# A change to a kernel

A Trainium2 kernel in raw Bass. Each change is traced through the code before it is run; then its result is given, and at the end why.

## The inputs

From the reference program:

~~~python
D_MODEL = 1024
BATCH = 1
SEQ = 256
DEPTH = 1
EPS = 1e-6
POOL_WINDOWS = (2, 4, 8, 16)
N_POOL_GROUPS = len(POOL_WINDOWS)
POOL_WIDTH = D_MODEL // 2
POOL_GC = POOL_WIDTH // N_POOL_GROUPS
HEAD_DIM = 64
N_Q_HEADS = (D_MODEL // 2) // HEAD_DIM
N_KV_HEADS = 2
GROUP = N_Q_HEADS // N_KV_HEADS
ATTN_WIDTH = N_Q_HEADS * HEAD_DIM
KV_WIDTH = N_KV_HEADS * HEAD_DIM
WINDOW = 128
BLOCK = 128
NEG_INF = -1e30
ROPE_THETA = 500000.0
ROT_DIM = HEAD_DIM // 4
N_BRANCHES = 2
GATE_WIDTH = N_BRANCHES * D_MODEL
IN_SPLITS = (POOL_WIDTH, POOL_WIDTH + ATTN_WIDTH, POOL_WIDTH + ATTN_WIDTH + KV_WIDTH,
             POOL_WIDTH + ATTN_WIDTH + 2 * KV_WIDTH)
IN_WIDTH = POOL_WIDTH + ATTN_WIDTH + 2 * KV_WIDTH + GATE_WIDTH
D_FF = 4 * D_MODEL
DEPTH_2 = 2
GRID_W = 64
CTX_LEN = 256
N_MIXERS = 3
FFN_HIDDEN = -(-8 * D_MODEL // (3 * 256)) * 256
CONV_WIDTH = 3
MLA_HEADS = D_MODEL // 64
MLA_Q_LORA = 3 * D_MODEL // 4
MLA_KV_LORA = D_MODEL // 4
MLA_NOPE = 64
MLA_ROPE = 32
def setup_inputs(seed=0):
    out = dict(first_inputs(seed))
    for name, value in second_inputs(seed + 1).items():
        if name != "x":
            out[name + "_2"] = value
    return out
def setup_inputs(seed=0):
    import zlib
    import numpy as np
    out = dict(_drawn_inputs(seed))
    spreads = {}
    factors = {'b_in': 3.151,
     'attn_sinks': 4.764,
     'ctx_2': 24.871,
     'norm_mix_g_2': 6.808,
     'norm_ffn_g_2': 64.0,
     'conv_b_2': 64.0,
     'mla_q_norm_g_2': 64.0,
     'mla_w_q_up_2': 10.459,
     'mla_kv_norm_g_2': 64.0,
     'mla_qn_nope_g_2': 64.0,
     'mla_qn_rope_g_2': 64.0,
     'mla_kn_nope_g_2': 64.0,
     'mla_kn_rope_g_2': 64.0,
     'c_ctx_2': 3.572,
     'mla_w_in_2': 2.849,
     'mla_w_kv_up_2': 2.822,
     'mla_w_out_2': 2.831}
    for name, (base, spread) in spreads.items():
        noise = np.random.default_rng([zlib.crc32(name.encode()), seed]).standard_normal(out[name].shape)
        drawn = base * np.exp(spread * noise) if base else spread * noise
        out[name] = jnp.asarray(drawn.astype(out[name].dtype))
    for name, factor in factors.items():
        out[name] = (out[name] * factor).astype(out[name].dtype)
    return out
~~~

## The kernel

This version passes the check below. Parts that the changes do not touch are left out, as marked.

~~~python
import contextlib
from collections import Counter
import concourse.bass as bass
import numpy as np
from concourse import mybir
P = 128
D = 1024
KT = D // P
SEQ = 256
NT = SEQ // P
CHUNK = 4096
COLS = 512
EPS = 1e-6
ALIGN = 512
POOL_WINDOWS = (2, 4, 8, 16)
POOL = 512
HEADS = 8
HD = 64
KVH = 2
IN_W = 3328
Q0, K0, V0, G0 = POOL, POOL + HEADS * HD, POOL + HEADS * HD + KVH * HD, POOL + HEADS * HD + 2 * KVH * HD
# ... lines 22 to 24 left out
GH = 4
NOPE, ROPE, VD = 64, 32, 64
QK = NOPE + ROPE
# ... lines 28 to 31 left out
SECTIONS = (
    ("w_in", 2, 4096), ("w_kv", 1, 2048), ("w_gates", 4, 4096), ("w_branch", 4, 4096), ("w_out", 2, 4096), ("mod_scale", 2, 4096),
    ("mlp", 24, 4096), ("mod_gate0", 2, 4096), ("conv_in", 8, 3072), ("conv_out", 2, 4096),
# ... lines 35 to 37 left out
    ("ffn1", 16, 4096), ("ffn1_half", 1, 2048),
)
def _stream():
    def weight(section, i, width=CHUNK):
        return (section, i, width, False)
# ... lines 43 to 51 stand in the diff
        out += [weight("conv_in", f, 3072)] + first[f:f + 1]
    out += [weight("conv_out", 0), weight("conv_out", 1)]
    out += [weight("ffn0_first", 0), mod("mod_gate1", 0), weight("ffn0_half", 0, 2048), mod("mod_gate1", 1)]
    second = [mod("mlp", 13), mod("mlp", 15), mod("mlp", 19), mod("mlp", 21)] + [mod("ffn0", 4 * i + 1) for i in range(4)]
    second += [mod("mod_gate2", 0), mod("mod_gate2", 1), mod("mod_gate3", 0), mod("mod_gate3_half", 0)]
    for i in range(4):
        for j, at in enumerate((0, 2, 3)):
            out += [weight("ffn0", 4 * i + at), second[3 * i + j]]
    out += [weight("ffn0", i) for i in (16, 17, 18)] + [weight("mla_in", i, KT * MLA_W) for i in (2, 0, 1)]
    out += [weight("mla_kv", 0, KVT * COLS), weight("mla_q", 0, QKT * GH * QK)]
    for g in range(1, MH // GH):
        out += [weight("mla_q", g, QKT * GH * QK), weight("mla_kv", g, KVT * COLS)]
    out += [weight("mla_out", 0), weight("mla_out", 1)] + [weight("ffn1", i) for i in range(16)] + [weight("ffn1_half", 0, 2048)]
    return out
STREAM = _stream()
# ... lines 67 to 73 stand in the diff
COL_NAMES = (("g_mix", KT), ("g_mlp", KT), ("pool_scale", 4), ("norm_mix", 2 * KT), ("norm_ffn", 2 * KT),
             ("q_norm", QKT), ("kv_norm", KVT), ("conv_k0", KT), ("conv_k1", KT), ("conv_k2", KT), ("conv_b", KT),
             ("cond", 2 * KT), ("mod_b", 64))
COL, _at = {}, 0
# ... lines 78 to 95 left out
        self.n, self.turn, self.per = Counter(), None, {}
    def at(self, name, back=0):
        value = self.n[name] - back
        assert value >= 0, name
        if self.turn is not None and self.per.get(name):
            assert value > 0, name
            return self.turn * self.per[name] + value
        return value
    def step(self, name, k=1):
        self.n[name] += k
        return self.at(name)
# ... lines 107 to 115 left out
        self.turn, self.per = None, {}
def build(nc, a, out):
# ... lines 118 to 120 left out
    def at(name, shape, offset, dtype=f32):
        return nc.alloc_sbuf_tensor_at(name, shape, dtype, offset=base + offset)
    K = 1024
    raw = at("raw", [P, 2, CHUNK], 0)
    w_hi = at("w_hi", [P, 2, CHUNK], 32 * K, f32r)
    w_lo = at("w_lo", [P, 2, CHUNK], 64 * K, f32r)
    x = at("x", [P, NT, D], 96 * K)
    ACT0 = 104 * K
    act_parts = at("act_parts", [P, 2, 2, KT, SEQ], ACT0, f32r)
    act_hi, act_lo = act_parts[:, 0, :, :, :], act_parts[:, 1, :, :, :]
    XN0 = 136 * K
    xn = at("xn", [P, 2, D], XN0)
# ... lines 133 to 147 left out
    stat = at("stat", [P, 160], M1 + 6 * K + 64 + 512)
    coef = at("coef", [P, 4, KT, 2], M1 + 6 * K + 64 + 512 + 640)
    PH = -(-(M1 + 6 * K + 64 + 512 + 640 + 256) // ALIGN) * ALIGN
    END = nc.sbuf_usable_end - base
    assert PH + 48 * K <= END, (PH, END)
    proj = at("proj", [P, NT, IN_W], PH)
    w_pool = at("w_pool", [P, 4, P], PH + 26 * K)
    diff = at("diff", [P, 4, SEQ], PH + 28 * K)
    qT = at("qT", [HD, HEADS, SEQ], PH + 32 * K)
    g_post1 = at("g_post1", [P, D], PH + 32 * K)
# ... lines 158 to 160 left out
    ypool_hi = at("ypool_hi", [P, 4, SEQ], ACT0 + 8 * K, f32r)
    ypool_lo = at("ypool_lo", [P, 4, SEQ], ACT0 + 12 * K, f32r)
    yattn_hi = at("yattn_hi", [P, 4, SEQ], ACT0 + 24 * K, f32r)
    yattn_lo = at("yattn_lo", [P, 4, SEQ], ACT0 + 28 * K, f32r)
# ... lines 165 to 171 left out
    mlp = at("mlp", [P, NT, D], PH + 24 * K)
    h1 = at("h1", [P, 2, NT, COLS], PH + 32 * K)
# ... lines 174 to 219 left out
    def row(name, n):
        return rows[:, ROW[name]:ROW[name] + n]
    def table(name, n, parts=P, j=0):
        return tab[0:parts, TAB[name] + j:TAB[name] + j + n]
    ident = table("ident", P)
# ... lines 225 to 230 stand in the diff
    mod_ps = nc.alloc_psum_tensor("mod_ps", [P, COLS], f32)
    small = nc.alloc_psum_tensor("small", [P, COLS], f32)
    S = nc.alloc_semaphore
    loaded = [S("loaded0"), S("loaded1")]
    first_quarter_loaded = [S("first_quarter_loaded0"), S("first_quarter_loaded1"), S("first_quarter_loaded2")]
# ... lines 236 to 242 left out
    hi_ready = S("hi_ready")
    lo_ready = S("lo_ready")
# ... lines 245 to 248 left out
    post1_loaded = S("post1_loaded")
# ... lines 250 to 252 left out
    gemm_done = S("gemm_done")
    gemm_read = S("gemm_read")
    tr_done = S("tr_done")
    tr_read = S("tr_read")
# ... lines 257 to 264 left out
    ss_done = S("ss_done")
    root_ready = S("root_ready")
    rstd_ready = S("rstd_ready")
    xn_ready = S("xn_ready")
    norm_hi = S("norm_hi")
    norm_ready = S("norm_ready")
    x_ready = S("x_ready")
    dve_chain = S("dve_chain")
    gates_ready = S("gates_ready")
# ... lines 274 to 276 left out
    scores_done = S("scores_done")
    pv_done = S("pv_done")
    sink_in = S("sink_in")
    sink_exp = S("sink_exp")
# ... lines 281 to 286 stand in the diff
    h_hi = S("h_hi")
    h_lo = S("h_lo")
    pe_root = S("pe_root")
    pe_sum = S("pe_sum")
# ... lines 291 to 310 left out
        half = width // 2
        return [(h * half, (h + 1) * half) for h in range(2)]
    with nc.Block() as block:
        @block.sync
        def _(sp):
            def slot_free(at):
# ... lines 317 to 320 left out
                else:
                    sp.wait_ge(lo_ready, 2 * (WEIGHT_AT.index(at - 2) + 1))
            def load_mla_in(i, slot):
                first, second = (a["mla_in"][c].rearrange("p (k n) -> p k n", k=KT) for c in range(2))
# ... lines 325 to 327 left out
                elif i == 1:
                    cut = COLS - MLA_W
                    sp.dma_start(dst[:, :, 0:cut], first[:, :, MLA_W:COLS]).then_inc(loaded[slot], 16)
                    sp.dma_start(dst[:, :, cut:MLA_W], second[:, :, 0:MLA_W - cut]).then_inc(rest_loaded[0], 16)
                else:
                    cut = MLA_W - ROPE
                    sp.dma_start(dst[:, :, 0:cut], second[:, :, COLS - cut:COLS]).then_inc(loaded[slot], 16)
# ... lines 335 to 339 left out
            for i, (section, k, width, _) in enumerate(STREAM):
# ... lines 341 to 343 left out
                elif i == 0:
# ... lines 345 to 347 left out
                    sp.dma_start(proj[:, 1, 0:G0], spread_bias(0, G0)).then_inc(bias_loaded, 16)
# ... lines 349 to 351 left out
                if i == 1:
                    sp.dma_start(proj[:, 1, G0:IN_W], spread_bias(G0, IN_W)).then_inc(bias_rest_loaded, 16)
                    sp.dma_start(mask[:, :], a["mask"]).then_inc(bias_rest_loaded, 16)
                    sp.dma_start(w_pool[:, :, :], a["w_pool"].rearrange("g c d -> c g d")).then_inc(bias_rest_loaded, 16)
            for t in range(NT):
                sp.wait_ge(x_ready, X_UPDATES - NT + 1 + t)
# ... lines 358 to 360 left out
        def _(pool):
            def gate_bias(g, slots):
                src = a["mod_gate_b"][2 * g:2 * g + 2, :].rearrange("(o a) n -> o (a n)", o=1).to_broadcast([P, D])
                for k in slots:
# ... lines 365 to 373 stand in the diff
            def chained(ins):
                ins.then_inc(pe_chain, 1)
                pool.wait_ge(pe_chain, n.step("chain"))
            every = [P, 2 * NT, ROPE]
            pool.wait_ge(pe_rstd, 1)
            chained(pool.tensor_tensor(pe[:, :, :], pe[:, :, :],
                                       stat[:, RS + 8:RS + 12].rearrange("p (t o) -> p t o", o=1).to_broadcast(every), ALU.mult))
            chained(pool.tensor_tensor(pe[:, :, :], pe[:, :, :],
# ... lines 382 to 392 left out
            pool.wait_ge(gemm_done, UNITS_BEFORE_MLA)
            for tt in range(2 * NT):
                last = pool.tensor_copy(kg[:, tt, :, NOPE:QK], pe[:, tt:tt + 1, :].to_broadcast([P, GH, ROPE]))
            last.then_inc(pe_in_keys, 1)
            def turned_queries(g, t):
                def halves(ap, k):
# ... lines 399 to 401 left out
                src, tmp = qg[:, t, :, NOPE:QK], qr_t[:, t, :, :]
# ... lines 403 to 406 left out
                pool.tensor_tensor(src, src, tmp, ALU.add).then_inc(q_rotated, 1)
            def late_keys(g):
                pool.wait_ge(keys_recip, g + 1)
                for tt in range(NT, 2 * NT):
                    k = kg[:, tt, :, 0:NOPE]
                    rstd = stat[:, GQ + NT * GH + GH * tt:GQ + NT * GH + GH * tt + GH].rearrange("p (a o) -> p a o", o=1)
                    pool.tensor_tensor(k, k, rstd.to_broadcast([P, GH, NOPE]), ALU.mult).then_inc(late_keys_ready, 1)
# ... lines 414 to 421 left out
        def _(te):
            n = Count()
            def chunk():
                n.step("chunk")
                split_half(1)
                return (n.n["chunk"] - 1) % 2
            def split_half(back):
                te.wait_ge(lo_ready, 2 * n.at("chunk") - back)
            def weights(s, j0, j1):
                return w_hi[:, s, j0:j1], w_lo[:, s, j0:j1]
# ... lines 432 to 436 left out
            def unit():
                n.step("unit")
                if n.n["unit"] > rot["banks"]:
                    te.wait_ge(gemm_read, n.at("unit", rot["banks"]))
                return bank[(n.n["unit"] - 1 - rot["first"]) % rot["banks"]]
            def product(dst, terms, second=None, also=None, before_last=None, pauses=None):
                for j, ((sh, sl), (mh, ml)) in enumerate(terms):
                    for signal, value in (pauses or {}).get(j, ()):
                        te.wait_ge(signal, value)
                    if before_last and j == len(terms) - 1:
                        before_last()
                    if j == second:
                        split_half(0)
                        if also:
                            also()
                    te.matmul(dst, sh, mh, start=(j == 0), stop=False)
                    te.matmul(dst, sh, ml, start=False, stop=False)
                    last = te.matmul(dst, sl, mh, start=False, stop=(j == len(terms) - 1))
                return last
# ... lines 456 to 463 left out
            def act_rows(tt, k):
                t = slice((tt % NT) * P, (tt % NT + 1) * P)
                return act_hi[:, tt // NT, k, t], act_lo[:, tt // NT, k, t]
            def turn(pieces):
                n.step("tr")
                if n.n["tr"] > 2:
                    te.wait_ge(tr_read, n.at("tr", 2))
                dst = turned[(n.n["tr"] - 1) % 2]
                for j, src in enumerate(pieces):
                    m = src.shape[-1]
                    last = te.transpose(dst[0:m, j * P:(j + 1) * P], src, ident)
                last.then_inc(tr_done, 1)
            def turn_rows(buf):
                te.wait_ge(xn_ready, n.step("xn"))
                for half in range(2):
                    turn([xn[:, buf, (4 * half + j) * P:(4 * half + j + 1) * P] for j in range(4)])
            def mod_product(j, of):
                m = n.step("mod")
                at, slot = MOD_AT[m - 1] // 2, MOD_AT[m - 1] % 2
                te.wait_ge(loaded[slot], 16 * (at + 1))
                if m == 1:
                    te.wait_ge(cond_ready, 1)
                if j == 0 and n.n["batch"]:
                    te.wait_ge(mod_row_ready, n.at("batch"))
                if j == of - 1:
                    n.step("batch")
                for k in range(KT):
                    q = 32 * (k % 4)
                    last = te.matmul(mod_ps[q:q + 32, :], cond[:, k, 6 - 2 * j:38 - 2 * j], raw[:, slot, k * COLS:(k + 1) * COLS],
                                     start=(j == 0 and k < 4), stop=(j == of - 1 and k >= 4))
                last.then_inc(mod_done, 1)
# ... lines 495 to 535 left out
            def rows_chunk():
                s = chunk()
                for t in range(NT):
                    b = unit()
                    product(b[:, :], [(act_rows(t, k), weights(s, k * COLS, (k + 1) * COLS)) for k in range(KT)],
                            second=4 if t == 0 else None).then_inc(gemm_done, 1)
# ... lines 542 to 548 left out
            def scores(u):
# ... lines 550 to 552 left out
                for e in range(2):
                    last = te.matmul(b[:, e * nk:(e + 1) * nk], qT[:, 2 * p + e, t * P:(t + 1) * P], kT[:, p // 2, 0:nk],
                                     start=True, stop=True)
                last.then_inc(gemm_done, 1)
# ... lines 557 to 559 left out
            def values(u, tr):
# ... lines 561 to 563 left out
                te.wait_ge(tr_read, tr)
                for e in range(2):
                    for j in range(t + 1):
                        last = te.matmul(small[:, (2 * p + e) * HD:(2 * p + e + 1) * HD], pT[:, u % 2, e * (t + 1) + j, :],
                                         proj[:, j, V0 + (p // 2) * HD:V0 + (p // 2 + 1) * HD], start=(j == 0), stop=(j == t))
                last.then_inc(pv_done, 1)
# ... lines 570 to 577 left out
            te.wait_ge(tr_read, n.at("tr"))
# ... lines 579 to 581 left out
            for pair in range(2):
                b = unit()
                for g in (2 * pair, 2 * pair + 1):
                    last = te.matmul(b[:, (g % 2) * SEQ:(g % 2 + 1) * SEQ], w_pool[:, g, :], diff[:, g, :], start=True, stop=True)
                last.then_inc(gemm_done, 1)
            for u in range(2, 4):
                scores(u)
            rows_chunk()
            attend(0)
            for u in range(4, 8):
# ... lines 592 to 629 stand in the diff
            def down():
                s = chunk()
                for t in range(NT):
                    b = unit()
                    product(b[:, :], [((h1_hi[:, j, t * P:(t + 1) * P], h1_lo[:, j, t * P:(t + 1) * P]),
                                       weights(s, j * COLS, (j + 1) * COLS)) for j in range(8)],
                            second=4 if t == 0 else None, also=hidden_split).then_inc(gemm_done, 1)
# ... lines 637 to 644 stand in the diff
                    turn_rows(0)
                down()
                if i == 1:
                    mod_turn()
                if i == 2:
                    turn_rows(1)
# ... lines 651 to 657 left out
            def conv_in():
                s = chunk()
                for part in (1, 2, 0):
                    b = unit()
                    product(b[:, :].rearrange("p (s t) -> p s t", s=2), [(w, moving(k)) for k, w in enumerate(conv_weights(s, part))],
                            second=5 if part == 1 else None).then_inc(gemm_done, 1)
            rotation(3)
            mod_product(0, 2)
            te.wait_ge(norm_ready, n.step("norm", 4))
            s = chunk()
            for j, part in enumerate((1, 2, 0)):
                b = unit()
                product(b[:, SEQ:2 * SEQ], [(w, (act_hi[:, 1, k, :], act_lo[:, 1, k, :])) for k, w in enumerate(conv_weights(s, part))],
                        second=5 if part == 1 else None)
                if j < 2:
                    turn_rows(j)
            te.wait_ge(norm_ready, n.step("norm", 4))
            for j, part in enumerate((1, 2, 0)):
                product(bank[j][:, 0:SEQ], [(w, (act_hi[:, 0, k, :], act_lo[:, 0, k, :])) for k, w in enumerate(conv_weights(s, part))]
                        ).then_inc(gemm_done, 1)
# ... lines 678 to 893 left out
            def o_rows(first=False):
                s = chunk()
                for t in range(NT):
# ... lines 897 to 899 left out
                    product(b[:, :], [((o_hi[:, k, q], o_lo[:, (k + 2) % KT, q]), weights(s, k * COLS, (k + 1) * COLS)) for k in range(KT)],
                            second=4 if t == 0 else None).then_inc(gemm_done, 1)
# ... lines 902 to 905 left out
            te.wait_ge(norm_ready, n.step("norm", 4))
# ... lines 907 to 913 left out
            def down1(p, kts, since):
                te.wait_ge(hidden_ready, n.at("hidden", since))
                s = chunk()
                for t in range(NT):
                    for cb in range(2):
                        b = unit()
                        product(b[:, :], [((h3_hi[:, p, k, t * P:(t + 1) * P], h3_lo[:, p, k, t * P:(t + 1) * P]),
                                           weights(s, (kts * cb + k) * COLS, (kts * cb + k + 1) * COLS)) for k in range(kts)],
                                second=0 if cb == 1 and t == 0 else None).then_inc(gemm_done, 1)
# ... lines 923 to 936 left out
        def _(act):
            n = Count()
            def split(width=CHUNK, rest=None, halves=(0, 1)):
                if 0 in halves:
                    n.step("split")
                c = n.n["split"]
                if c > WEIGHTS:
                    return
                assert STREAM[WEIGHT_AT[c - 1]][2] == width, (c, width)
                s, at = (c - 1) % 2, WEIGHT_AT[c - 1]
                turns = 16 * (at // 2 + 1)
                if n.turn is not None:
                    turns = n.turn * (8 * n.per["split"]) + turns
                act.wait_ge(loaded[at % 2], turns)
                if rest is not None:
                    act.wait_ge(rest_loaded[rest], 16)
                if n.n["unit"]:
                    act.wait_ge(gemm_done, n.at("unit"))
                for first, end in [halves_of(width)[k] for k in halves]:
                    part = slice(first, end)
# ... lines 957 to 963 stand in the diff
                    act.activation(junk, src, ACT.Square, accum_out=stat[:, SS + k:SS + k + 1]).then_inc(ss_done, 1)
                    n.step("ss")
# ... lines 966 to 972 stand in the diff
                n.step("xn")
            def scaled_hi(dsts):
                for dst in dsts:
                    n.step("tr")
                    n.step("scaled")
                    act.wait_ge(tr_read, n.at("tr"))
# ... lines 979 to 981 left out
            def plain_hi(dst):
                n.step("tr")
                act.wait_ge(tr_done, n.at("tr"))
                k = (n.n["tr"] - 1) % 2
                width = int(np.prod(dst.shape[1:]))
                act.activation(dst, turned[k][:, 0:width].rearrange("p (a b) -> p a b", a=dst.shape[1]), ACT.Copy).then_inc(tr_hi, 1)
            def act_dst(hi, q, half, t):
                return hi[:, q, 4 * half:4 * half + 4, t * P:(t + 1) * P]
            def mod_copy(mods):
# ... lines 991 to 995 left out
                act.wait_ge(mod_done, n.step("mod", mods))
# ... lines 997 to 1004 left out
            def first_quarter(j):
                act.wait_ge(first_quarter_loaded[j] if j < 3 else loaded[0], 16)
                first, end = FIRST_QUARTERS[j]
                act.activation(w_hi[:, 0, first:end], raw[:, 0, first:end], ACT.Copy).then_inc(hi_ready if j % 2 else first_hi, 1)
# ... lines 1009 to 1024 left out
            def gates_sigmoid(k):
                split()
                for t in range(NT):
                    act.wait_ge(gemm_read, n.step("unit"))
                    g = proj[:, t, G0 + k * COLS:G0 + (k + 1) * COLS]
                    act.activation(g, g, ACT.Sigmoid).then_inc(gates_ready, 1)
            def exps(u):
# ... lines 1032 to 1036 left out
                for e in range(2):
                    last = act.activation(prob[:, u % 4, e, 0:nk], score[:, u % 2, e, 0:nk], ACT.Exp,
                                          bias=stat[:, NM + 2 * u + e:NM + 2 * u + e + 1],
                                          accum_out=stat[:, LS + 2 * u + e:LS + 2 * u + e + 1])
                last.then_inc(probs_ready, 1)
# ... lines 1042 to 1053 left out
            for pair in range(2):
                act.wait_ge(gemm_read, n.step("unit"))
                act.activation(ypool_hi[:, 2 * pair:2 * pair + 2, :], diff[:, 2 * pair:2 * pair + 2, :], ACT.Copy).then_inc(pool_hi, 1)
# ... lines 1057 to 1065 left out
            act.wait_ge(gemm_done, n.at("unit"))
            act.dma_start(g_post1[:, :], a["g_mix_post"].rearrange("(o n) -> o n", o=1).to_broadcast([P, D])).then_inc(post1_loaded, 16)
            split()
            n.step("unit", 4)
            for t in range(NT):
                plain_hi(yattn_hi[:, 0:4, t * P:(t + 1) * P])
# ... lines 1072 to 1105 stand in the diff
            rot = {"first": 0}
            def square_hidden(k):
                split()
                for pair in range(2):
                    if n.n["square"] >= 4:
                        act.wait_ge(hidden_ready, n.at("square", 3))
                    for e in range(2):
                        first_part(h1[:, k, pair, e * SEQ:(e + 1) * SEQ])
# ... lines 1114 to 1116 left out
            def mlp_turn(i):
# ... lines 1118 to 1123 left out
                if i == 2:
                    act.wait_ge(ctx_loaded, 16)
                    roots([(ctx[:, t, :], xn[:, t, :], t) for t in range(NT)], D)
                    for t in range(NT):
                        rows_out(xn[:, t, :], ctx[:, t, :], t)
                    high(1, 0)
                split(CHUNK if i < 3 else 3072)
                n.step("unit", 2)
                if i == 1:
                    mod_turned()
                if i == 2:
# ... lines 1135 to 1145 stand in the diff
            rows_out(xn[:, 1, :], x[:, 1, :], 1)
            high(0, 0)
            high(0, 1)
            split(3072)
            act.wait_ge(tr_done, n.at("tr"))
# ... lines 1151 to 1165 left out
            def norm_both(ahead):
                def root(tt):
                    act.wait_ge(x_ready, n.step("x"))
                    roots([(res(tt), junk[:, :], tt)], D)
                def high(t):
                    scaled_hi([act_dst(act_hi, 0, half, t) for half in range(2)])
# ... lines 1172 to 1371 left out
        def _(ve):
            n = Count()
            def chained(ins):
                ins.then_inc(dve_chain, 1)
                ve.wait_ge(dve_chain, n.step("chain"))
            def split(width=CHUNK, halves=(0, 1)):
                if 0 in halves:
                    n.step("split")
                if n.n["split"] > WEIGHTS:
                    return
                s, at = (n.n["split"] - 1) % 2, WEIGHT_AT[n.n["split"] - 1]
                for half in halves:
                    first, end = halves_of(width)[half]
                    part = slice(first, end)
                    ve.wait_ge(hi_ready, 2 * n.at("split") - 1 + half)
                    ve.tensor_tensor(w_lo[:, s, part], raw[:, at % 2, part], w_hi[:, s, part].bitcast(f32),
                                     ALU.subtract).then_inc(lo_ready, 1)
# ... lines 1389 to 1391 left out
            def unit():
                ve.wait_ge(gemm_done, n.step("unit"))
                return bank[(n.n["unit"] - 1 - rot["first"]) % rot["banks"]]
            def recips(ks):
                for k in ks:
                    ve.wait_ge(root_ready, n.step("root"))
                    ve.reciprocal(stat[:, RS + k:RS + k + 1], stat[:, RT + k:RT + k + 1]).then_inc(rstd_ready, 1)
                    n.step("rstd")
# ... lines 1400 to 1429 left out
            def plain_rows(hi, lo):
                n.step("tr")
                ve.wait_ge(tr_hi, n.step("tr_hi"))
                b = (n.n["tr"] - 1) % 2
                m, w = lo.shape[1], lo.shape[2]
                ve.tensor_tensor(lo, turned[b][:, 0:m * w].rearrange("p (a b) -> p a b", a=m), hi.bitcast(f32),
                                 ALU.subtract).then_inc(tr_read, 1)
            def act_dst(buf, q, half, t):
                return buf[:, q, 4 * half:4 * half + 4, t * P:(t + 1) * P]
            def gain_cols(name, j, m):
                return col(name, j, m).rearrange("p (a o) -> p a o", o=1)
            def gained(name, t):
                return [(gain_cols(name, 4 * half, 4), None, act_dst(act_hi, 0, half, t), act_dst(act_lo, 0, half, t)) for half in range(2)]
# ... lines 1443 to 1463 left out
            def post_norm(src, g, t):
                recips([t])
                ve.wait_ge(rstd_ready, n.at("rstd"))
                chained(ve.scalar_tensor_tensor(src, src, stat[:, RS + t:RS + t + 1], g[:, :], ALU.mult, ALU.mult))
                ve.tensor_tensor(x[:, t, :], x[:, t, :], src, ALU.add).then_inc(x_ready, 1)
                n.step("x")
# ... lines 1470 to 1527 left out
            ve.tensor_copy(kT[:, :, :], turned[(n.n["tr"] - 1) % 2][0:HD, :].rearrange("p (j t) -> p j t", j=KVH)).then_inc(tr_read, 1)
            gates_bias(1)
            def maxima(u):
# ... lines 1531 to 1537 left out
                ve.scalar_tensor_tensor(sc, b[:, 0:2 * nk].rearrange("p (e k) -> p e k", e=2), HD ** -0.5, seen,
                                        ALU.mult, ALU.add).then_inc(gemm_read, 1)
# ... lines 1540 to 1543 left out
            def probs_out(first):
                t = first // 4
                ve.wait_ge(negmax_ready, first + 4)
                ve.tensor_tensor(stat[:, ES + 8 * t:ES + 8 * t + 8], row("sinks", HEADS), stat[:, NM + 8 * t:NM + 8 * t + 8],
                                 ALU.add).then_inc(sink_in, 1)
                for u in range(first, first + 4):
# ... lines 1550 to 1553 left out
                    ve.tensor_copy(pT[:, u % 2, 0:m, :], turned[(n.n["tr"] - 1) % 2][:, 0:m * P].rearrange("p (a b) -> p a b", a=m)
                                   ).then_inc(tr_read, 1)
# ... lines 1556 to 1573 left out
            for pair in range(2):
                g = slice(2 * pair, 2 * pair + 2)
                ve.wait_ge(pool_hi, pair + 1)
                ve.tensor_tensor(ypool_lo[:, g, :], diff[:, g, :], ypool_hi[:, g, :].bitcast(f32), ALU.subtract).then_inc(pool_lo, 1)
            gates_bias(2)
            probs_out(0)
            for u in range(4, 8):
# ... lines 1581 to 1622 stand in the diff
                b = unit()
                ve.wait_ge(part_copied, n.step("part"))
                ve.tensor_tensor(dst, dst, b[:, SEQ:2 * SEQ], ALU.add).then_inc(gemm_read, 1)
            def rectify(i, k):
# ... lines 1627 to 1640 left out
            def down_rows(cb, width=CHUNK):
                split(width)
                for t in range(NT):
                    b = unit()
                    dst = mlp[:, t, cb * COLS:(cb + 1) * COLS]
                    ve.tensor_tensor(dst, b[:, :], dst, ALU.add).then_inc(gemm_read, 1)
# ... lines 1647 to 1702 left out
            def add_gated(tt, cb, g, last):
# ... lines 1704 to 1708 left out
                ins = ve.tensor_tensor(r, r, gated[:, k, :], ALU.add)
# ... lines 1710 to 1901 left out
                    ve.tensor_copy(prT[:, u % 4, :, :], turned[(n.n["tr"] - 1) % 2][:, :].rearrange("p (a b) -> p a b", a=4)).then_inc(tr_read, 1)
# ... lines 1903 to 2036 left out
    mlp = []
    up, down = _blocks(v["w_up"][0]), v["w_down"][0]
# ... lines 2039 to 2068 left out
    for name, n, width in SECTIONS:
# ... lines 2070 to 2098 left out
~~~

## The check

Each version is built for the chip and then run in the instruction-level simulator with its race detector on. The run must end, and the outputs must be finite and agree with the reference within bounds. A version can fail by a data race, a semaphore race, a deadlock, NaN or inf, wrong values, a read of memory that it has not written, or a refusal by the build. The simulator fills memory that was never written with NaN and refuses most reads of bytes that still belong to an earlier tile. The race detector takes semaphore waits and drains, with what follows from them, as order. Queue order serves between TensorE's matmuls and transposes, except in the row-tile case below; on another engine it does not order a compute instruction's write after an earlier compute instruction's read, whatever the distance. It also counts as data races, when nothing orders them, two engines on one PSUM bank and 32-partition quadrant, reads included; two matmuls from different row tiles of one tiling mode into one bank and quadrant; and two Pool instructions in which different Q7 cores both read or both write the same 16 partitions, the cores being counted from each operand's start partition. A wait on an engine's compute instruction covers its earlier compute instructions. Most reads of SBUF or PSUM bytes last written under another tensor's name are refused, padding included.

## Change 1, to the kernel above

~~~diff
--- before.py
+++ after.py
@@ -43,9 +43,10 @@
     def mod(section, i):
         return (section, i, CHUNK, True)
     out = [weight("w_in", 0), weight("w_in", 1), weight("w_kv", 0, 2048)] + [weight("w_gates", i) for i in range(4)]
-    out += [weight("w_branch", 0), mod("w_branch", 1), weight("w_branch", 2), mod("w_branch", 3), weight("w_out", 0), weight("w_out", 1)]
-    out += [mod("mod_scale", 0), weight("mlp", 0), mod("mod_scale", 1)] + [weight("mlp", j) for j in (2, 4, 5)]
-    for i in range(1, 4):
+    out += [weight("w_branch", 0), weight("w_branch", 2), weight("w_out", 0), weight("w_out", 1)]
+    out += [weight("mlp", 0), mod("w_branch", 1), weight("mlp", 2), weight("mlp", 4), mod("w_branch", 3), weight("mlp", 5)]
+    out += [weight("mlp", 6), mod("mod_scale", 0), weight("mlp", 8), weight("mlp", 10), mod("mod_scale", 1), weight("mlp", 11)]
+    for i in range(2, 4):
         out += [weight("mlp", 6 * i + j) for j in (0, 2, 4, 5)]
     first = [mod("mod_gate0", 0), mod("mod_gate0", 1), mod("mlp", 1), mod("mlp", 3), mod("mlp", 7), mod("mlp", 9)]
     for f in range(KT):
@@ -67,7 +68,7 @@
 WEIGHT_AT = [i for i, c in enumerate(STREAM) if not c[3]]
 MOD_AT = [i for i, c in enumerate(STREAM) if c[3]]
 WEIGHTS = len(WEIGHT_AT)
-X_UPDATES = 16
+X_UPDATES = 14
 FIRST_QUARTERS = [(j * CHUNK // 4, (j + 1) * CHUNK // 4) for j in range(4)]
 UNITS_BEFORE_CONV = 2 * 3 + 2 + 2 * 4 + 8 + 2 + 8 + 4 + 4 * 12
 UNITS_BEFORE_MLA = 218
@@ -225,6 +226,7 @@
     SS, RT, RS = 0, 16, 32
     NM, LS, ES, RD = 48, 64, 80, 96
     MX, NSINK, EPSC, UNREAD = 112, 120, 128, 132
+    HALF_SS, HALF_MS, FF_SS, FF_MS, FF_EPS = 134, 136, 138, 140, 142
     GQ = 0
     bank = [nc.alloc_psum_tensor(f"bank{i}", [P, COLS], f32) for i in range(4)]
     turned = [nc.alloc_psum_tensor(f"turned{i}", [P, COLS], f32) for i in range(2)]
@@ -281,6 +283,11 @@
     pool_hi = S("pool_hi")
     pool_lo = S("pool_lo")
     merged_ready = S("merged_ready")
+    mix_squared = S("mix_squared")
+    half_mean = S("half_mean")
+    x_half_ready = S("x_half_ready")
+    x_squared = S("x_squared")
+    ff_eps_ready = S("ff_eps_ready")
     h_ready = S("h_ready")
     hidden_ready = S("hidden_ready")
     silu_ready = S("silu_ready")
@@ -365,9 +372,9 @@
                     pool.dma_start(gate[:, k, :], src).then_inc(gate_bias_loaded, 16)
             pool.wait_ge(gemm_done, UNITS_BEFORE_CONV)
             gate_bias(0, (0, 1))
-            pool.wait_ge(x_ready, 8)
+            pool.wait_ge(x_ready, 6)
             gate_bias(1, (0, 1))
-            pool.wait_ge(x_ready, 12)
+            pool.wait_ge(x_ready, 10)
             gate_bias(2, (0,))
             gate_bias(3, (1,))
             n = Count()
@@ -592,38 +599,78 @@
                 scores(u)
             rows_chunk()
             attend(4)
-            def branch(hi, lo):
-                s = chunk()
-                for cb in range(2):
-                    for t in range(NT):
-                        b = unit()
-                        product(b[:, :], [((hi[:, k, t * P:(t + 1) * P], lo[:, k, t * P:(t + 1) * P]),
-                                           weights(s, (4 * cb + k) * COLS, (4 * cb + k + 1) * COLS)) for k in range(4)],
-                                second=0 if cb == 1 and t == 0 else None).then_inc(gemm_done, 1)
-            mod_product(0, 4)
+            def branch_unit(s, hi, lo, cb, t):
+                b = unit()
+                product(b[:, :], [((hi[:, k, t * P:(t + 1) * P], lo[:, k, t * P:(t + 1) * P]),
+                                   weights(s, (4 * cb + k) * COLS, (4 * cb + k + 1) * COLS)) for k in range(4)],
+                        second=0 if cb == 1 and t == 0 else None).then_inc(gemm_done, 1)
+            def turn_merged(half, t):
+                te.wait_ge(merged_ready, 2 * t + half + 1)
+                turn([proj[:, t, G0 + (4 * half + j) * P:G0 + (4 * half + j + 1) * P] for j in range(4)])
+                return n.n["tr"]
+            def mix_unit(s, t, merged, second=None):
+                b = unit()
+                product(b[:, :], [(act_rows(t, k), weights(s, k * COLS, (k + 1) * COLS)) for k in range(KT)], second=second,
+                        pauses={0: [(tr_read, merged[0])], 4: [(tr_read, merged[1])]}).then_inc(gemm_done, 1)
             te.wait_ge(pool_lo, 2)
-            branch(ypool_hi, ypool_lo)
+            s = chunk()
+            branch_unit(s, ypool_hi, ypool_lo, 0, 0)
             te.wait_ge(small_read, n.at("small"))
             for t in range(NT):
                 turn([proj[:, t, j * P:(j + 1) * P] for j in range(4)])
-            mod_product(1, 4)
-            te.wait_ge(tr_read, n.at("tr"))
-            branch(yattn_hi, yattn_lo)
-            for half in range(2):
-                for t in range(NT):
-                    te.wait_ge(merged_ready, 2 * half + t + 1)
-                    turn([proj[:, t, G0 + (4 * half + j) * P:G0 + (4 * half + j + 1) * P] for j in range(4)])
-            te.wait_ge(tr_read, n.at("tr"))
-            rows_chunk()
-            rows_chunk()
-            mod_product(2, 4)
-            turn_rows(0)
-            mod_product(3, 4)
-            turn_rows(1)
-            def up(first=False):
+            values_turned = n.n["tr"]
+            for cb, t in ((1, 0), (0, 1), (1, 1)):
+                branch_unit(s, ypool_hi, ypool_lo, cb, t)
+            te.wait_ge(tr_read, values_turned)
+            s = chunk()
+            for cb, t in ((0, 0), (1, 0), (0, 1)):
+                branch_unit(s, yattn_hi, yattn_lo, cb, t)
+            first_half = turn_merged(0, 0)
+            branch_unit(s, yattn_hi, yattn_lo, 1, 1)
+            s_mix0 = chunk()
+            merged_rows = [(first_half, turn_merged(1, 0))]
+            mix_unit(s_mix0, 0, merged_rows[0], 4)
+            merged_rows.append((turn_merged(0, 1), turn_merged(1, 1)))
+            s_mix1 = chunk()
+            mix_unit(s_mix1, 0, merged_rows[0], 4)
+            mix_unit(s_mix0, 1, merged_rows[1])
+            def turn_x(t):
+                for half in range(2):
+                    te.wait_ge(x_half_ready, 2 * t + half + 1)
+                    turn([x[:, t, (4 * half + j) * P:(4 * half + j + 1) * P] for j in range(4)])
+            turn_x(0)
+            mix_unit(s_mix1, 1, merged_rows[1])
+            def first_up():
+                c = n.step("chunk")
+                s = (c - 1) % 2
+                units = []
+                def tokens(t):
+                    before = n.n["norm"]
+                    n.step("norm", 2)
+                    for f in range(4):
+                        if t == 0:
+                            units.append(unit())
+                        for j in range(KT):
+                            if f == 0 and j in (0, 4):
+                                te.wait_ge(norm_ready, before + 1 + j // 4)
+                                te.wait_ge(hi_ready, 2 * c - 1 + j // 4)
+                            te.matmul(units[f][:, :].rearrange("p (a t) -> p a t", a=2)[:, :, t * P:(t + 1) * P],
+                                      w_hi[:, s, j * COLS + f * P:j * COLS + (f + 1) * P], act_parts[:, :, 0, j, t * P:(t + 1) * P],
+                                      start=(t == j == 0), stop=False)
+                tokens(0)
+                mod_product(0, 4)
+                turn_x(1)
+                tokens(1)
+                for f in range(4):
+                    for j in range(KT):
+                        if f == 0 and j in (0, 4):
+                            te.wait_ge(lo_ready, 2 * c - 1 + j // 4)
+                        last = te.matmul(units[f][:, 0:SEQ], w_lo[:, s, j * COLS + f * P:j * COLS + (f + 1) * P], act_hi[:, 0, j, :],
+                                         start=False, stop=(j == KT - 1))
+                    last.then_inc(gemm_done, 1)
+                n.step("hidden", 2)
+            def up():
                 s = chunk()
-                if first:
-                    te.wait_ge(norm_ready, n.step("norm", 4))
                 for f in range(4):
                     product_parts([weights(s, j * COLS + f * P, j * COLS + (f + 1) * P) for j in range(KT)], second=4 if f == 0 else None)
                 n.step("hidden", 2)
@@ -637,8 +684,15 @@
             def hidden_split():
                 te.wait_ge(hidden_ready, n.at("hidden"))
             def mlp_turn(i):
-                up(i == 0)
+                if i:
+                    if i == 1:
+                        mod_product(2, 4)
+                    up()
+                else:
+                    first_up()
                 up()
+                if i < 2:
+                    mod_product(2 * i + 1, 4)
                 te.wait_ge(hidden_ready, n.at("hidden", 2))
                 down()
                 if i == 2:
@@ -957,7 +1011,7 @@
                     act.activation(w_hi[:, s, part], raw[:, at % 2, part], ACT.Copy).then_inc(hi_ready, 1)
             def fetch_root_table():
                 act.activation(stat[:, UNREAD:UNREAD + 1], stat[:, EPSC:EPSC + 1], ACT.Sqrt)
-            def roots(sources, width):
+            def roots(sources, width, eps=EPSC):
                 for src, junk, k in sources:
                     if n.n["ss"]:
                         act.wait_ge(ss_done, n.at("ss"))
@@ -966,7 +1020,7 @@
                 act.wait_ge(ss_done, n.at("ss"))
                 for src, junk, k in sources:
                     act.activation(stat[:, RT + k:RT + k + 1], stat[:, SS + k:SS + k + 1], ACT.Sqrt,
-                                   bias=stat[:, EPSC:EPSC + 1], scale=1.0 / width).then_inc(root_ready, 1)
+                                   bias=stat[:, eps:eps + 1], scale=1.0 / width).then_inc(root_ready, 1)
             def rows_out(dst, src, k):
                 act.wait_ge(rstd_ready, n.step("rstd"))
                 act.activation(dst, src, ACT.Copy, scale=stat[:, RS + k:RS + k + 1]).then_inc(xn_ready, 1)
@@ -1072,34 +1126,46 @@
             split()
             n.step("unit", 4)
             for half in range(2):
-                for t in range(NT):
-                    plain_hi(act_dst(act_hi, 0, half, t))
+                plain_hi(act_dst(act_hi, 0, half, 0))
             split()
-            n.step("unit", 2)
-            split()
-            n.step("unit", 2)
-            def root_before(src, scratch, t):
+            for half in range(2):
+                plain_hi(act_dst(act_hi, 0, half, 1))
+            def mlp_root(t):
                 act.wait_ge(gemm_read, n.at("unit", 1 - t))
-                roots([(src(t), scratch, t)], D)
+                act.wait_ge(ff_eps_ready, 1)
+                roots([(mlp[:, t, :], h1[:, 0, :, :].rearrange("p a b -> p (a b)"), t)], D, eps=FF_EPS + t)
                 n.step("rstd")
             def root_after(t):
                 act.wait_ge(x_ready, n.step("x"))
                 roots([(x[:, t, :], xn[:, t, :], t)], D)
             def high(q, t):
                 scaled_hi([act_dst(act_hi, q, half, t) for half in range(2)])
-            def mixed(t):
-                return proj[:, t, 0:D]
-            diff_rows = diff[:, :, :].rearrange("p a b -> p (a b)")
-            root_before(mixed, diff_rows, 0)
-            root_after(0)
-            root_before(mixed, diff_rows, 1)
-            rows_out(xn[:, 0, :], x[:, 0, :], 0)
-            root_after(1)
+            def mixed_square(cb, t):
+                act.wait_ge(gemm_done, n.step("unit"))
+                act.wait_ge(ss_done, n.at("ss"))
+                at = SS + t if cb else HALF_SS + t
+                act.activation(diff[:, 2 * cb:2 * cb + 2, :].rearrange("p a b -> p (a b)"), bank[(n.n["unit"] - 1) % 4][:, :], ACT.Square,
+                               accum_out=stat[:, at:at + 1]).then_inc(mix_squared, 1)
+                act.wait_ge(mix_squared, n.step("mixed"))
+            def mixed_root(t):
+                act.wait_ge(half_mean, t + 1)
+                act.activation(stat[:, RT + t:RT + t + 1], stat[:, SS + t:SS + t + 1], ACT.Sqrt,
+                               bias=stat[:, HALF_MS + t:HALF_MS + t + 1], scale=1.0 / D).then_inc(root_ready, 1)
+                n.step("rstd")
+            mixed_square(0, 0)
+            mixed_square(1, 0)
+            mixed_root(0)
+            high(0, 0)
+            mixed_square(0, 1)
+            split()
+            mixed_square(1, 1)
+            mixed_root(1)
+            high(0, 1)
+            for t in range(NT):
+                act.wait_ge(x_half_ready, 2 * t + 2)
+                act.activation(xn[:, t, :], x[:, t, :], ACT.Square, accum_out=stat[:, FF_SS + t:FF_SS + t + 1]).then_inc(x_squared, 1)
             act.dma_start(ctx[:, :, :], a["ctx"].rearrange("(t p) d -> p t d", p=P)).then_inc(ctx_loaded, 16)
             act.dma_start(g_post2[:, :], a["g_mlp_post"].rearrange("(o n) -> o n", o=1).to_broadcast([P, D])).then_inc(post2_loaded, 16)
-            rows_out(xn[:, 1, :], x[:, 1, :], 1)
-            high(0, 0)
-            high(0, 1)
             def first_part(dst):
                 act.wait_ge(gemm_done, n.step("unit"))
                 act.activation(dst, bank[(n.n["unit"] - 1 - rot["first"]) % 4][:, 0:SEQ], ACT.Copy).then_inc(part_copied, 1)
@@ -1135,11 +1201,8 @@
                     high(1, 1)
             for i in range(4):
                 mlp_turn(i)
-            def mlp_rows(t):
-                return mlp[:, t, :]
-            h1_rows = h1[:, 0, :, :].rearrange("p a b -> p (a b)")
-            root_before(mlp_rows, h1_rows, 0)
-            root_before(mlp_rows, h1_rows, 1)
+            mlp_root(0)
+            mlp_root(1)
             root_after(0)
             rows_out(xn[:, 0, :], x[:, 0, :], 0)
             root_after(1)
@@ -1581,42 +1644,64 @@
                 maxima(u)
             gates_bias(3)
             probs_out(4)
-            def branch(g0, first):
-                split()
-                for cb in range(2):
-                    for t in range(NT):
-                        b = unit()
-                        g = proj[:, t, g0 + cb * COLS:g0 + (cb + 1) * COLS]
-                        ve.wait_ge(gates_ready, 2 * (first + cb) + t + 1)
-                        ve.tensor_tensor(g, g, b[:, :], ALU.mult).then_inc(gemm_read, 1)
-                        if first:
-                            ve.wait_ge(gemm_read, n.at("unit"))
-                            m = proj[:, t, G0 + cb * COLS:G0 + (cb + 1) * COLS]
-                            ve.tensor_tensor(m, m, g, ALU.add).then_inc(merged_ready, 1)
-            branch(G0, 0)
+            def branch_rows(g0, first, cb, t):
+                b = unit()
+                g = proj[:, t, g0 + cb * COLS:g0 + (cb + 1) * COLS]
+                ve.wait_ge(gates_ready, 2 * (first + cb) + t + 1)
+                ve.tensor_tensor(g, g, b[:, :], ALU.mult).then_inc(gemm_read, 1)
+                if first:
+                    ve.wait_ge(gemm_read, n.at("unit"))
+                    m = proj[:, t, G0 + cb * COLS:G0 + (cb + 1) * COLS]
+                    ve.tensor_tensor(m, m, g, ALU.add).then_inc(merged_ready, 1)
+            def merged_low(half, t):
+                plain_rows(act_dst(act_hi, 0, half, t), act_dst(act_lo, 0, half, t))
+            split()
             for t in range(NT):
                 plain_rows(yattn_hi[:, 0:4, t * P:(t + 1) * P], yattn_lo[:, 0:4, t * P:(t + 1) * P])
-            branch(G0 + D, 2)
+            for t in range(NT):
+                for cb in range(2):
+                    branch_rows(G0, 0, cb, t)
+            split(halves=(0,))
+            branch_rows(G0 + D, 2, 0, 0)
+            split(halves=(1,))
+            branch_rows(G0 + D, 2, 1, 0)
+            merged_low(0, 0)
+            branch_rows(G0 + D, 2, 0, 1)
+            merged_low(1, 0)
+            branch_rows(G0 + D, 2, 1, 1)
+            split()
             for half in range(2):
-                for t in range(NT):
-                    plain_rows(act_dst(act_hi, 0, half, t), act_dst(act_lo, 0, half, t))
+                merged_low(half, 1)
+            ve.wait_ge(post1_loaded, 16)
             def mixed_rows(cb, t):
                 b = unit()
-                ve.tensor_copy(proj[:, t, cb * COLS:(cb + 1) * COLS], b[:, :]).then_inc(gemm_read, 1)
+                part = slice(cb * COLS, (cb + 1) * COLS)
+                ve.wait_ge(mix_squared, 2 * t + cb + 1)
+                ve.tensor_tensor(proj[:, t, part], b[:, :], g_post1[:, part], ALU.mult).then_inc(gemm_read, 1)
+                if not cb:
+                    ve.tensor_scalar(stat[:, HALF_MS + t:HALF_MS + t + 1], stat[:, HALF_SS + t:HALF_SS + t + 1], 1.0 / D, EPS,
+                                     ALU.mult, ALU.add).then_inc(half_mean, 1)
+            def mixed_added(t):
+                recips([t])
+                ve.wait_ge(rstd_ready, n.at("rstd"))
                 ve.wait_ge(gemm_read, n.at("unit"))
+                for half in range(2):
+                    part = slice(half * COLS, (half + 1) * COLS)
+                    ve.scalar_tensor_tensor(x[:, t, part], proj[:, t, part], stat[:, RS + t:RS + t + 1], x[:, t, part],
+                                                   ALU.mult, ALU.add).then_inc(x_half_ready, 1)
+            mixed_rows(0, 0)
+            mixed_rows(1, 0)
+            mixed_added(0)
+            scaled_rows(gained("g_mlp", 0))
+            mixed_rows(0, 1)
             split()
-            for t in range(NT):
-                mixed_rows(0, t)
-            split()
-            ve.wait_ge(post1_loaded, 16)
-            mixed_rows(1, 0)
-            post_norm(proj[:, 0, 0:D], g_post1, 0)
             mixed_rows(1, 1)
-            recips([0])
-            post_norm(proj[:, 1, 0:D], g_post1, 1)
-            recips([1])
-            scaled_rows(gained("g_mlp", 0))
+            mixed_added(1)
             scaled_rows(gained("g_mlp", 1))
+            ve.wait_ge(x_squared, NT)
+            means = stat[:, FF_MS:FF_MS + NT]
+            chained(ve.tensor_scalar(means, stat[:, FF_SS:FF_SS + NT], 1.0 / D, EPS, ALU.mult, ALU.add))
+            ve.scalar_tensor_tensor(stat[:, FF_EPS:FF_EPS + NT], means, EPS, means, ALU.mult, ALU.mult).then_inc(ff_eps_ready, 1)
             ve.memset(mlp[:, :, :], 0.0).then_inc(dve_chain, 1)
             ve.wait_ge(dve_chain, n.step("chain"))
             def both_parts(dst):
~~~

### Trace

1. The diff, hunk by hunk.
- `_stream`: the four `mod` chunks move behind MLP weights. `X_UPDATES` and the Pool waits fall by 2.
- New `stat` columns 134–143 and five semaphores.
- PE: branch, mix and first `up` are interleaved per token block; `turn_x` transposes x itself; the mods move into the MLP.
- ACT: `mixed_square`, `mixed_root`, x squares into `xn`, and `mlp_root` with `FF_EPS`.
- DVE: `branch_rows`, `merged_low`, `mixed_rows`, `mixed_added`, `FF_EPS`.

2. Stream length. The old segment was 6+6+4 = 16 entries and the new one is 4+6+6 = 16, so later parity is kept. Positions: 7 w_branch0 (weight 8), 8 w_branch2 (9), 9 and 10 w_out (10, 11), 11 mlp0 (12), 12 mod, 13 mlp2 (13), 14 mlp4 (14), 15 mod, 16 mlp5 (15), 17 mlp6 (16), 18 mod, 19 mlp8 (17), 20 mlp10 (18), 21 mod, 22 mlp11 (19). The order among mods is unchanged, so `MOD_AT` agrees with j = 0..3.

3. Are ACT splits still matched to slots? The MLP has 16 splits, the last at width 3072 for conv_in 0 (weight 28), so they start at 13. The four before are 9, 10, 11, 12. New ACT: split 10 after counting chunk 7; then 4 more units make chunk 8; that needs counting again with the right start. The visible context opens with split 9, steps 4 units (chunk 8), then split 10, steps 4 (chunk 9), then split 11, then three `mixed_square` steps, then split 12. Unit 3 is the last use of `s_mix0` (weight 10), the slot of weight 12. The units total 12, as before. DVE splits 9, 10 in two halves (only half 0 steps), 11, 12: the same count.

4. Can the branch phase deadlock? PE does pool unit (0,0), two turns, then three units. DVE takes split 9 and both `plain_rows` before the branch rows; ACT's `plain_hi` needs only those turns. Unit order (0,0),(1,0),(0,1),(1,1) equals DVE's loop `for t` / `for cb`. `merged_ready` reaches 1..4 in the order waited by `2 * t + half + 1`. PE's turns, ACT's `plain_hi` and DVE's `merged_low` all go (0,0),(1,0),(0,1),(1,1) in (half, t). DVE's split 11 waits for ACT, which waits for chunk 9, whose last unit needs old `gemm_read` values and, through `turn_merged(0, 0)`, `merged_ready` 1, which DVE raises in `branch_rows` before that split. No cycle.

5. Mix products. `pauses` hold k 0–3 for the first turn's `tr_read` and k 4–7 for the second's. `second=4` waits for the second `lo_ready` half while that chunk is current; the t = 1 units follow both. yattn and ypool lie in q = 1 of `act_parts` (ACT0+8K..16K and +24K..32K); the merged rows use q = 0, so branch products are not overwritten.

6. PSUM sharing. ACT reads the mix bank after `gemm_done`, and DVE reads it only after `mix_squared >= 2 * t + cb + 1`; values 1..4 come in the same order. PE refills it after `gemm_read`. The Trainium skill's PSUM page counts reads by two engines on one bank and quadrant as collisions; that wait separates them.

7. Scratch and statistics. `diff[:, 2*cb:2*cb+2]` is 512 elements, matching the bank. Its last PE, ACT and DVE readers precede through `pool_hi`, `pool_lo`, then PE's `gemm_done`. The memset of `mlp` covers PH+24K..32K, including `diff`; DVE has by then waited for `mix_squared` 4. Columns 134–143 fit in 160 and each is written before its first read: `half_mean` guards HALF_MS, `x_squared` FF_SS, `ff_eps_ready` FF_EPS.

8. Values. `mixed_root` takes sqrt(SS/D + HALF_SS/D + EPS), the full mean. `g_post1` is multiplied before the row scale, which commutes. For the MLP, x is left unnormalised; with a squared hidden layer (`square_hidden`) the output grows by m = mean + EPS, and the bias EPS·m² is exactly what `means * EPS * means` gives. Gains still come from `gained("g_mlp", t)`.

9. Is `act` overwritten under t = 1 mix products? `high(0, 0)` writes only columns 0–127, after `turn_x(0)`, which follows both t = 0 units. `high(0, 1)` waits through `turn_x(1)`, after the last mix unit. PE completions are in order. x writes by `mixed_added` precede each turn by `x_half_ready`, and later x writes follow `x_squared` and the turns.

10. `first_up` in PSUM. `start=(t == j == 0)` clears the bank's bits once; the output covers columns 0–127 and 256–383. For t = 1 the bits of 128–255 and 384–511 are clear, so j = 0 overwrites and the rest adds. The `w_lo` pass adds to columns 0–255. The skill's has_written rule supports this. `hi_ready` 23, 24 and `lo_ready` 23, 24 guard weight 12. The fourth `unit()` waits for DVE's `mixed_rows(1, 1)`, which needs split 12 and `mixed_square(1, 1)`; neither needs tokens(0) to finish.

11. Loads against mods. Position 14 needs mod 1, issued after tokens(0) from position 12, which needs `lo_ready` 22. Mod 2 (position 15) needs weight 13's `lo_ready`, available during the second `up`. Mod 3 needs weight 15; mod 4 needs weight 17, split while i = 1 runs. All products precede `mod_turn` at i = 1. The ACT call of `mod_copy` is in left-out lines, so its place cannot be checked.

12. Correction of step 3's false start: split 9 precedes the first 4-unit step, split 10 waits for chunk 8 and split 11 for chunk 9; each slot is free. Counters: rstd and root lose two on both ACT and DVE; xn loses two on ACT and PE; x loses two on both, and 14, 6 and 10 agree. h1 overlaying `g_post1` is written only after `first_up`, behind DVE's last read through `x_half_ready` and PE.

13. Weighing. Nothing printed breaks. The riskiest access is the shared bank read by ACT and DVE, closed by `ve.wait_ge(mix_squared, 2 * t + cb + 1)`; the remaining doubt is the unseen place of `mod_copy`. The forecast is a pass.

Verdict before the run: it passes the check (chance of passing: 77 in 100).

### Result

The version passed the check. It also gave the right result on a Trainium2 chip.

## Why change 1 passed

A near version failed with a data race:

~~~text
PsumBankConflict: PSUM bank conflict (core 0): DVE READ(bank2) and the earlier Activation READ(bank2) both use PSUM bank 2, partitions 0-31, and nothing orders them: the earlier instruction is Activation instruction #74 and engine DVE is only synchronized with Activation instructions through #73.
Prior Instruction I-7618 : ACT Activation wait:S[ss_done]>=2 out=[dt.float32@diff_70_set:[[1024, 128], [1, 512]], dt.float32@stat_66_set+134:[[160, 128], [1, 1]]] in=[dt.float32@bank2_set:[[512, 128], [1, 512]], 0, 1, 0] func=ActivationFunctionType.Square  update:S[mix_squared]++1
[cut]
~~~

From that version to this one (the hunks that bear on the fault; 4 others are left out):

~~~diff
--- before.py
+++ after.py
@@ -651,5 +651,4 @@
                         if t == 0:
                             units.append(unit())
-                            te.wait_ge(mix_squared, f + 1)
                         for j in range(KT):
                             if f == 0 and j in (0, 4):
@@ -1678,7 +1677,7 @@
                 b = unit()
                 part = slice(cb * COLS, (cb + 1) * COLS)
+                ve.wait_ge(mix_squared, 2 * t + cb + 1)
                 ve.tensor_tensor(proj[:, t, part], b[:, :], g_post1[:, part], ALU.mult).then_inc(gemm_read, 1)
                 if not cb:
-                    ve.wait_ge(mix_squared, 2 * t + 1)
                     ve.tensor_scalar(stat[:, HALF_MS + t:HALF_MS + t + 1], stat[:, HALF_SS + t:HALF_SS + t + 1], 1.0 / D, EPS,
                                      ALU.mult, ALU.add).then_inc(half_mean, 1)
~~~

The easiest place to break is the shared reading of each mix bank: `mixed_square` reads it on ACT and `mixed_rows` reads it on DVE, both released by the same `gemm_done`. The Trainium skill's PSUM page counts two engines on one bank and quadrant as a collision, with ScalarE and VectorE reads included; the message applies the same rule.

In this version `ve.wait_ge(mix_squared, 2 * t + cb + 1)` stands before the `tensor_tensor` that reads `b[:, :]`. The four units come in the order (0,0), (1,0), (0,1), (1,1) in (cb, t) on ACT and DVE, so the waits are 1, 2, 3, 4.

The near version waited only inside `if not cb:`, after the read. Its message shows it: I-7618 is a `Square` of bank2 into `stat` column 134, `HALF_SS` for t = 0, so the first `mixed_square(0, 0)`. It is reported unordered against a DVE read of that bank, likely the one in `mixed_rows(0, 0)`.

The moved wait also replaces PE's removed `te.wait_ge(mix_squared, f + 1)`: PE's `unit()` waits for `gemm_read`, which DVE raises only after `mix_squared`, so the bank is not refilled under ACT's read.

The trace in hindsight. The forecast was right. Step 6 decided it, and step 13 named the line that the near version lacked before its read. Step 3 is false where it says "split 10 after counting chunk 7": split 9 comes before the first `n.step("unit", 4)`, so split 10 waits for chunk 8, as step 12 then puts right. The other counts hold: 16 stream entries, 12 units, 23 and 24 for weight 12, and 14, 6 and 10 for x. Step 8 leans on the name `square_hidden` for the squared hidden layer; the squaring itself is not among the printed lines. Step 11 leaves the place of `mod_copy` open; the pass settles that doubt for the simulator, and the chip's right result agrees.

To carry over. When a change lets a second engine read a PSUM bank that another already reads, check that a wait on the first reader stands before the second engine's read itself, and that the release to the refilling matmul follows both reads.
